# A change to a kernel

A Trainium2 kernel in Tile. Each change is traced through the code before it is run; then its result is given, and at the end why.

## The inputs

From the reference program:

~~~python
D_MODEL = 2048
BATCH = 1
SEQ = 256
DEPTH = 2
NORM_EPS = 1e-6
MIX_WIDTH = D_MODEL
CONV_CH = MIX_WIDTH // 2
CONV_K = 3
GLA_HEADS = 4
GLA_DV = (MIX_WIDTH // 2) // GLA_HEADS
GLA_DK = GLA_DV // 2
GLA_GATE_RANK = 16
GLA_GATE_TEMP = 16.0
GLA_CHUNK = 64
ATTN_HEADS = 16
ATTN_HEAD_DIM = D_MODEL // ATTN_HEADS
DILATED_GROUPS = ((128, 1), (512, 4), (2048, 16))
ATTN_BLOCK = 128
D_FF = 4 * D_MODEL
N_EVEN = (DEPTH + 1) // 2
N_ODD = DEPTH // 2
IN_SIZES = (CONV_CH, CONV_CH, CONV_CH, GLA_HEADS * GLA_DK, GLA_HEADS * GLA_DK,
            GLA_HEADS * GLA_DV, GLA_HEADS * GLA_DV, GLA_GATE_RANK)
IN_OFFSETS = tuple(int(v) for v in np.cumsum(IN_SIZES)[:-1])
IN_COLS = sum(IN_SIZES)
kernel_name = "hybrid_conv_gla_dilated_trunk"
_first_inputs = setup_inputs
_narrow_inputs = setup_inputs
~~~

The reference program's inputs, by name, type and shape:

~~~text
x: float32 [1, 256, 2048]
norm_mix_g: float32 [2, 2048]
norm_mlp_g: float32 [2, 2048]
final_norm_g: float32 [2048]
hyb_w_in: float32 [1, 2048, 6160]
conv_w: float32 [1, 3, 1024]
gla_w_gate2: float32 [1, 16, 512]
gla_b_gate: float32 [1, 512]
gla_norm_g: float32 [1, 256]
hyb_w_out: float32 [1, 2048, 2048]
attn_w_qkv: float32 [1, 2048, 6144]
attn_w_o: float32 [1, 2048, 2048]
mlp_w1: float32 [2, 2048, 8192]
mlp_w2: float32 [2, 8192, 2048]
~~~

## The kernel

This version passes the check below.

~~~python
import math
from collections import deque
from contextlib import ExitStack
import numpy as np
import concourse.bass as bass
import concourse.tile as tile
from concourse import mybir
from concourse._compat import with_exitstack
F32 = mybir.dt.float32
F32R = mybir.dt.float32r
U8 = mybir.dt.uint8
AF = mybir.ActivationFunctionType
OP = mybir.AluOpType
AX = mybir.AxisListType
P = 128
T = 256
D = 2048
NK = D // P
HEADS = 16
DH = 128
GH = 4
DK = 128
DV = 256
CONV = 1024
DFF = 8192
NCHUNK = 4
EPS = 1e-6
C_MIX0, C_MLP0, C_MIX1, C_MLP1, C_FIN = 0, 16, 32, 48, 64
C_CONV = 80
C_GLA = 104
N_VEC = 106
class Group:
    def __init__(self, src, first, n, kind, rhs, evac, korder=None):
        self.src, self.first, self.n, self.kind = src, first, n, kind
        self.rhs, self.evac, self.korder = rhs, evac, korder
        self.ps = {}
@with_exitstack
def trunk_kernel(ctx: ExitStack, tc, xin, vecs, w_in, w_gate, w_gate2, w_out, w_qkv, w_o, w1, w2,
                 cmat, dlmat, masks, out):
    nc = tc.nc
    pe, dve, act = nc.tensor, nc.vector, nc.scalar
    PSUM = bass.MemoryType.PSUM
    const = ctx.enter_context(tc.tile_pool(name="const", bufs=1))
    wts = ctx.enter_context(tc.tile_pool(name="wts", bufs=1))
    tmp = ctx.enter_context(tc.tile_pool(name="tmp", bufs=2))
    psum = ctx.enter_context(tc.tile_pool(name="psum", bufs=8, space=PSUM))
    ctx.enter_context(tc.manual_schedule())
    RAW, WB, LA = 6, 4, 3
    def bank(name):
        return psum.tile([P, 512], F32, tag="ps", name=name)
    vec = const.tile([P, N_VEC], F32, name="vec")
    cm = const.tile([P, 2, P], F32, name="cm")
    ident, cums = cm[:, 0, :], cm[:, 1, :]
    ones = const.tile([P, 1], F32, name="ones")
    x = const.tile([P, NK, T], F32, name="x")
    gpool = tc.alloc_tile_pool(name="gla", bufs=1)
    msk = gpool.tile([P, 8, P], U8, name="msk")
    wg2 = gpool.tile([P, 512], F32, name="wg2")
    ap_ = {}
    def end_gla():
        while bg:
            advance()
        gpool.release()
        ap_["p"] = ctx.enter_context(tc.tile_pool(name="att", bufs=2, reuse_waits="tile"))
        ap_["dl"] = ap_["p"].tile([P, 2, 384], F32, bufs=1, name="dl")
        act.dma_start(ap_["dl"], dlmat)
    act.dma_start(vec, vecs)
    dve.memset(ones, 1.0)
    steps = []
    def add(g):
        for i in range(g.n):
            steps.append((g, i))
    raws, his, los = {}, {}, {}
    def load(s):
        g, i = steps[s]
        raws[s] = wts.tile([P, 1024], F32, tag="raw", bufs=RAW, name=f"raw{s}")
        nc.sync.dma_start(raws[s], g.src[g.first + i])
    def split(s):
        r = raws.pop(s)
        h = his[s] = wts.tile([P, 1024], F32R, tag="wh", bufs=WB, name=f"wh{s}")
        lo = los[s] = wts.tile([P, 1024], F32R, tag="wl", bufs=WB, name=f"wl{s}")
        act.activation(h, r, AF.Copy)
        dve.tensor_tensor(lo, r, h.bitcast(F32), op=OP.subtract)
    def mm(out_, lhsT, rhs, start, stop):
        pe.matmul(out_, lhsT=lhsT, rhs=rhs, start=start, stop=stop, skip_group_check=True)
    def sub_a(g, i, j, wh, wl):
        if j not in g.ps:
            g.ps[j] = bank(f"acc{j}")
        p = g.ps[j]
        for kk in range(2):
            n = 2 * i + kk
            rhs = g.rhs(n)
            c = slice(kk * 512 + j * P, kk * 512 + (j + 1) * P)
            mm(p, wh[:, c], rhs, n == 0, False)
            mm(p[:, T:], wl[:, c], rhs[:, :T], False, n == 15)
    def sub_b(g, i, j, wh, wl):
        tt, kk = divmod(j, 2)
        if tt not in g.ps:
            g.ps[tt] = bank(f"accv{tt}")
        p = g.ps[tt]
        n = 2 * i + kk
        a = g.rhs(n)
        hi, lo = a[:, tt * P:(tt + 1) * P], a[:, T + tt * P:T + (tt + 1) * P]
        c = slice(kk * 512, (kk + 1) * 512)
        mm(p, hi, wh[:, c], n == 0, False)
        mm(p, lo, wh[:, c], False, False)
        mm(p, hi, wl[:, c], False, n == 15)
    def sub_g(g, i, j, wh, wl):
        if 0 not in g.ps:
            g.ps[0] = bank("accg")
        p = g.ps[0]
        for kk in range(2 * j, 2 * j + 2):
            n = 8 * i + kk
            rhs = g.rhs(n)
            c = slice(kk * P, (kk + 1) * P)
            mm(p, wh[:, c], rhs, n == 0, False)
            mm(p[:, T:], wl[:, c], rhs[:, :T], False, n == 15)
    bg = deque()
    def advance():
        if bg:
            gen, every = bg[0]
            if next(gen, 0) == 0:
                bg.popleft()
    def spawn(gen):
        bg.append((gen, 1))
    def zipped(gens, gap):
        gens = list(gens)
        while gens:
            for g_ in list(gens):
                if next(g_, 0) == 0:
                    gens.remove(g_)
                else:
                    yield 1
                for _ in range(gap):
                    yield 1
    xs = {}
    def scale_split(k, col):
        t = const.tile([P, 2 * T], F32R, tag=f"xs{k}", name=f"xs{k}")
        g_ = vec[:, col + k:col + k + 1]
        act.activation(t[:, :T], x[:, k, :], AF.Copy, scale=g_)
        dve.scalar_tensor_tensor(t[:, T:], x[:, k, :], g_, t[:, :T].bitcast(F32),
                                 op0=OP.mult, op1=OP.subtract)
        xs[k] = t
    ssq = {}
    def square_sum(k):
        sq = tmp.tile([P, T], F32, tag="sq", name="sq")
        if k == 0:
            ssq["a"] = const.tile([P, T], F32, tag="ssq", bufs=2, name="ssq")
            act.activation(ssq["a"], x[:, k, :], AF.Square)
        else:
            act.activation(sq, x[:, k, :], AF.Square)
            dve.tensor_tensor(ssq["a"], ssq["a"], sq, op=OP.add)
    R = {}
    def rsqrt_cols(dst, src, scale, n):
        v = tmp.tile([P, 8], F32, tag="rv", name="rv")[:, :n]
        a = tmp.tile([P, 8], F32, tag="ra", name="ra")[:, :n]
        dve.tensor_scalar(v, src, scale, EPS, op0=OP.mult, op1=OP.add)
        act.activation(a, v, AF.Sqrt)
        dve.reciprocal(dst, a)
        dve.tensor_tensor(a, dst, dst, op=OP.mult)
        dve.tensor_tensor(a, a, v, op=OP.mult)
        dve.tensor_scalar(a, a, -0.5, 1.5, op0=OP.mult, op1=OP.add)
        dve.tensor_tensor(dst, dst, a, op=OP.mult)
    def norm_factor():
        a = ssq["a"]
        p = bank("pss")
        for tt in range(2):
            pe.matmul(p[:, tt:tt + 1], lhsT=a[:, tt * P:(tt + 1) * P], rhs=ones,
                      start=True, stop=True)
        yield 1
        c = R["c"] = const.tile([P, 2], F32, tag="rc", bufs=2, name="rc")
        rsqrt_cols(c, p[:, :2], 1.0 / D, 2)
        yield 1
        yield 1
        p = bank("prb")
        for tt in range(2):
            pe.matmul(p[:, tt * P:(tt + 1) * P], lhsT=c[:, tt:tt + 1].to_broadcast([P, P]),
                      rhs=ident, start=True, stop=True)
        yield 1
        b = R["b"] = const.tile([P, T], F32, tag="rb", bufs=2, name="rb")
        act.activation(b, p[:, :T], AF.Copy)
        yield 1
    def total(p, tag="u"):
        t = tmp.tile([P, T], F32, tag="t", bufs=3, name="t")
        act.activation(t, p[:, :T], AF.Copy)
        u = tmp.tile([P, T], F32, tag=tag, bufs=4, name=tag)
        dve.tensor_tensor(u, p[:, T:], t, op=OP.add)
        return u
    def split_into(t, v):
        act.activation(t[:, :T], v, AF.Copy)
        dve.tensor_tensor(t[:, T:], v, t[:, :T].bitcast(F32), op=OP.subtract)
    later = deque()
    def flush():
        while later:
            later.popleft()()
    def residual(k, p, col=None, last=False):
        dve.tensor_tensor(x[:, k, :], x[:, k, :], p[:, :T], op=OP.add)
        dve.tensor_tensor(x[:, k, :], x[:, k, :], p[:, T:], op=OP.add)
        if col is not None:
            def rest():
                if last:
                    xf[k] = const.tile([P, T], F32, tag=f"xs{k}", name=f"xf{k}")
                    act.activation(xf[k], x[:, k, :], AF.Copy,
                                   scale=vec[:, col + k:col + k + 1])
                else:
                    scale_split(k, col)
                square_sum(k)
                if k == NK - 1 and not last:
                    spawn(norm_factor())
            later.append(rest)
    ys = {}
    def y_tile(k):
        ys[k] = const.tile([P, 2 * T], F32R, tag=f"ys{k}", name=f"ys{k}")
        return ys[k]
    gl = {}
    def evac_qk(pair):
        def f(j, p):
            if j == 0:
                gl["q", pair] = gpool.tile([P, 2, T], F32, tag="gq", bufs=2, name="gq")
                gl["k", pair] = gpool.tile([P, 2, T], F32, tag="gk", bufs=2, name="gk")
            u = total(p)
            def rest():
                if j < 2:
                    dve.scalar_tensor_tensor(gl["q", pair][:, j, :], u, DK ** -0.5, R["b"],
                                             op0=OP.mult, op1=OP.mult)
                else:
                    dve.tensor_tensor(gl["k", pair][:, j - 2, :], u, R["b"], op=OP.mult)
                    if j == 3:
                        gl["qk_done", pair] = True
            later.append(rest)
        return f
    def evac_v(store, i):
        def f(tt, p):
            if tt == 0:
                store[i] = (ap_["p"] if ap_ else gpool).tile([P, 2, 512], F32, tag="v", bufs=2, name="v")
            act.activation(store[i][:, tt, :], p, AF.Copy, scale=R["c"][:, tt:tt + 1])
        return f
    def evac_glow(j, p):
        t = total(p)
        ga = gl["ga"] = gpool.tile([32, T], F32, tag="ga", bufs=1, name="ga")
        dve.memset(ga, 1.0)
        dve.tensor_tensor(ga[:16, :], t[:16, :], R["b"][:16, :], op=OP.mult)
        spawn(gates())
    def gates():
        yield 1
        la = gl["la"] = gpool.tile([P, 2, 512], F32, tag="la", bufs=1, name="la")
        for tt in range(2):
            p = bank("pz")
            pe.matmul(p, lhsT=gl["ga"][:17, tt * P:(tt + 1) * P], rhs=wg2[:17, :],
                      start=True, stop=True)
            yield 1
            e = gpool.tile([P, 512], F32, tag="e", name="e")
            act.activation(e, p, AF.Abs)
            act.activation(e, e, AF.Exp, scale=-1.0)
            act.activation(e, e, AF.Ln, bias=1.0)
            dve.scalar_tensor_tensor(la[:, tt, :], p, 0.0, e, op0=OP.min, op1=OP.subtract)
            yield 1
    def gla_pair(pair):
        q, k = gl["q", pair], gl["k", pair]
        la = gl["la"]
        p = bank("pg")
        for h in range(2):
            for tt in range(2):
                c = (2 * pair + h) * P
                pe.matmul(p[:, h * T + tt * P:h * T + (tt + 1) * P], lhsT=la[:, tt, c:c + P],
                          rhs=cums, start=True, stop=True)
        yield 1
        G = gpool.tile([P, 2, T], F32, tag="G", name="G")
        act.activation(G.rearrange("p h t -> p (h t)"), p, AF.Copy)
        yield 1
        AT = gpool.tile([P, 4, P], F32, tag="AT", name="AT")
        dve.memset(AT, 0.0)
        off = gpool.tile([P, 2, P], F32, tag="off", name="off")
        E, W, PS = {}, {}, {}
        def halves(t, b):
            v = t.rearrange("p h (n s b) -> p (h n) s b", s=2, b=b)
            return v[:, :, 0, :], v[:, :, 1, :]
        def expo(lv):
            b = 1 << lv
            e = E[lv] = gpool.tile([P, 2, T], F32, tag="E", bufs=2, name="E")
            if b <= 64:
                g0, g1 = halves(G, b)
                e0, e1 = halves(e, b)
                mid = g0[:, :, b - 1:b].to_broadcast([P, T // b, b])
                dve.tensor_tensor(e0, mid, g0, op=OP.subtract)
                if b < 64:
                    dve.tensor_tensor(e1, g1, mid, op=OP.subtract)
                else:
                    dve.tensor_copy(e1, g1)
            else:
                for h in range(2):
                    g_, e_ = G[:, h, :], e[:, h, :]
                    dve.tensor_scalar(e_[:, 64:128], g_[:, 64:128], -1.0, g_[:, 127:128],
                                      op0=OP.mult, op1=OP.add)
                    dve.tensor_scalar(e_[:, 0:64], g_[:, 0:64], -1.0, g_[:, 63:64],
                                      op0=OP.mult, op1=OP.add)
                    dve.tensor_scalar(e_[:, 0:64], e_[:, 0:64], g_[:, 127:128], None, op0=OP.add)
                    dve.tensor_copy(e_[:, 128:192], g_[:, 128:192])
                    dve.tensor_scalar(e_[:, 192:256], g_[:, 192:256], g_[:, 191:192], None,
                                      op0=OP.add)
            act.activation(e, e, AF.Exp)
        def weigh(lv):
            b = 1 << lv
            w = W[lv] = gpool.tile([P, 2, T], F32, tag="W", bufs=2, name="W")
            e = E.pop(lv)
            for s, src in ((0, k), (1, q)):
                dve.tensor_tensor(halves(w, b)[s], halves(e, b)[s], halves(src, b)[s], op=OP.mult)
        def score(lv):
            p = PS[lv] = bank("psc")
            for h in range(2):
                if lv == 7:
                    w = W[lv]
                    pe.matmul(p[:, h * P:(h + 1) * P], lhsT=w[:, h, :P], rhs=w[:, h, P:],
                              start=True, stop=True)
                else:
                    for tt in range(2):
                        c = slice(tt * P, (tt + 1) * P)
                        l, r = (k, q) if lv < 0 else (W[lv], W[lv])
                        pe.matmul(p[:, (2 * h + tt) * P:(2 * h + tt + 1) * P], lhsT=l[:, h, c],
                                  rhs=r[:, h, c], start=True, stop=True)
        def merge(lv):
            p = PS.pop(lv)
            W.pop(lv, None)
            if lv == 7:
                act.activation(off.rearrange("p h t -> p (h t)"), p[:, :T], AF.Copy)
            else:
                m = msk[:, lv + 1, :].unsqueeze(1).to_broadcast([P, 4, P])
                dve.copy_predicated(AT, m, p.rearrange("p (b t) -> p b t", b=4))
        for st in range(-1, 11):
            if 0 <= st < 8:
                expo(st)
            if 0 <= st - 1 < 8:
                weigh(st - 1)
                yield 1
            if -1 <= st - 2 < 8:
                score(st - 2)
                yield 1
            if st == 1:
                pass
            if -1 <= st - 3 < 8:
                merge(st - 3)
                yield 1
        yield 1
        v = gl["v"][pair]
        for h in range(2):
            po = bank("po")
            for dvt in range(2):
                c = slice(h * DV + dvt * P, h * DV + (dvt + 1) * P)
                o_ = po[:, dvt * T:(dvt + 1) * T]
                mm(o_[:, :P], v[:, 0, c], AT[:, 2 * h, :], True, True)
                mm(o_[:, P:], v[:, 0, c], off[:, h, :], True, False)
                mm(o_[:, P:], v[:, 1, c], AT[:, 2 * h + 1, :], False, True)
                yield 1
            sq = gpool.tile([P, 2, T], F32, tag="E", bufs=2, name="osq")
            act.activation(sq.rearrange("p d t -> p (d t)"), po, AF.Square)
            yield 1
            yield 1
            pss = bank("pos")
            for tt in range(2):
                for dvt in range(2):
                    mm(pss[:, tt:tt + 1], sq[:, dvt, tt * P:(tt + 1) * P], ones, dvt == 0,
                       dvt == 1)
            yield 1
            rc = tmp.tile([P, 2], F32, tag="orc", name="orc")
            rsqrt_cols(rc, pss[:, :2], 1.0 / DV, 2)
            yield 1
            yield 1
            prb = bank("porb")
            for tt in range(2):
                pe.matmul(prb[:, tt * P:(tt + 1) * P], lhsT=rc[:, tt:tt + 1].to_broadcast([P, P]),
                          rhs=ident, start=True, stop=True)
            yield 1
            rb = gpool.tile([P, T], F32, tag="orb", bufs=1, name="orb")
            act.activation(rb, prb[:, :T], AF.Copy)
            y = gpool.tile([P, 2, T], F32, tag="W", bufs=2, name="oy")
            dve.tensor_tensor(y, po.rearrange("p (d t) -> p d t", d=2),
                              rb.unsqueeze(1).to_broadcast([P, 2, T]), op=OP.mult)
            for dvt in range(2):
                n = (2 * pair + h) * 2 + dvt
                dve.tensor_tensor(y[:, dvt, :], y[:, dvt, :], gl["r", n], op=OP.mult)
                split_into(y_tile(8 + n), y[:, dvt, :])
                yield 1
    def evac_r(half):
        def f(j, p):
            u = total(p)
            n = 4 * half + j
            def rest():
                r = gl["r", n] = gpool.tile([P, T], F32, tag=f"r{n}", bufs=1, name=f"r{n}")
                dve.tensor_tensor(u, u, R["b"], op=OP.mult)
                act.activation(r, u, AF.Silu)
                act.activation(r, r, AF.Copy, scale=vec[:, C_GLA + n % 2:C_GLA + n % 2 + 1])
            later.append(rest)
        return f
    cv = {}
    def evac_conv(which, half):
        def f(j, p):
            n = 4 * half + j
            if which == "c":
                t = tmp.tile([P, T], F32, tag="t", bufs=3, name="t")
                act.activation(t, p[:, :T], AF.Copy)
                u = cv[n] = gpool.tile([P, T], F32, tag=f"cc{j}", bufs=1, name=f"cc{j}")
                dve.tensor_tensor(u, p[:, T:], t, op=OP.add)
                return
            u = total(p)
            def rest_x():
                dve.tensor_tensor(u, u, cv[n], op=OP.mult)
                dve.tensor_tensor(u, u, R["b2"], op=OP.mult)
                y = cv[n]
                w = [vec[:, C_CONV + i * 8 + n:C_CONV + i * 8 + n + 1] for i in range(3)]
                dve.tensor_scalar(y, u, w[2], None, op0=OP.mult)
                for s in (1, 2):
                    dve.scalar_tensor_tensor(y[:, s:], u[:, :T - s], w[2 - s], y[:, s:],
                                             op0=OP.mult, op1=OP.add)
            def rest_b():
                dve.tensor_tensor(u, u, R["b"], op=OP.mult)
                dve.tensor_tensor(u, u, cv[n], op=OP.mult)
                split_into(y_tile(n), u)
            later.append(rest_x if which == "x" else rest_b)
        return f
    at = {}
    def evac_aqk(pair):
        def f(j, p):
            if j == 0:
                at["q", pair] = ap_["p"].tile([P, 2, T], F32, tag="gq", name="aq")
                at["k", pair] = ap_["p"].tile([P, 2, T], F32, tag="gk", name="ak")
            u = total(p)
            def rest():
                dst = at["q" if j < 2 else "k", pair][:, j % 2, :]
                dve.tensor_tensor(dst, u, R["b"], op=OP.mult)
                if j == 3:
                    spawn(zipped([head(2 * pair), head(2 * pair + 1)], 1))
            later.append(rest)
        return f
    def head(h):
        q, k = at["q", h // 2][:, h % 2, :], at["k", h // 2][:, h % 2, :]
        v = at["v"][h // 4]
        vc = slice((h % 4) * DH, (h % 4 + 1) * DH)
        slope = 2.0 ** (-8.0 * (h + 1) / HEADS)
        bias = ap_["p"].tile([P, 384], F32, tag="bias", name="bias")
        dve.scalar_tensor_tensor(bias, ap_["dl"][:, 0, :], slope, ap_["dl"][:, 1, :], op0=OP.mult, op1=OP.add)
        ps = bank("pqk")
        pe.matmul(ps[:, :P], lhsT=q[:, :P], rhs=k[:, :P], start=True, stop=True)
        pe.matmul(ps[:, P:384], lhsT=q[:, P:], rhs=k, start=True, stop=True)
        yield 1
        st = ap_["p"].tile([P, 3, P], F32, tag="st", name="st")
        sf = st.rearrange("p b t -> p (b t)")
        dve.scalar_tensor_tensor(sf, ps[:, :384], DH ** -0.5, bias, op0=OP.mult, op1=OP.add)
        nm = ap_["p"].tile([P, 3], F32, tag="nm", name="nm")
        dve.tensor_reduce(nm, st, axis=AX.X, op=OP.max, negate=True)
        dve.tensor_tensor(nm[:, 1:2], nm[:, 1:2], nm[:, 2:3], op=OP.min)
        z = ap_["p"].tile([P, 2], F32, tag="z", name="z")
        act.activation(sf[:, :P], sf[:, :P], AF.Exp, bias=nm[:, 0:1], accum_out=z[:, 0:1])
        act.activation(sf[:, P:], sf[:, P:], AF.Exp, bias=nm[:, 1:2], accum_out=z[:, 1:2])
        yield 1
        dve.reciprocal(z, z)
        dve.tensor_scalar(sf[:, :P], sf[:, :P], z[:, 0:1], None, op0=OP.mult)
        dve.tensor_scalar(sf[:, P:], sf[:, P:], z[:, 1:2], None, op0=OP.mult)
        yield 1
        pt = bank("ppt")
        for b in range(3):
            pe.transpose(pt[:, b * P:(b + 1) * P], st[:, b, :], ident)
        yield 1
        pT = ap_["p"].tile([P, 384], F32, tag="pT", name="pT")
        act.activation(pT, pt[:, :384], AF.Copy)
        yield 1
        po = bank("pao")
        mm(po[:, :T], v[:, 0, vc], pT[:, :T], True, False)
        mm(po[:, P:T], v[:, 1, vc], pT[:, T:], False, True)
        yield 1
        y = y_tile(h)
        split_into(y, po[:, :T])
        yield 1
    hs = {}
    def evac_h(i):
        def f(j, p):
            u = total(p)
            n = 4 * i + j
            def rest():
                dve.tensor_tensor(u, u, R["b"], op=OP.mult)
                dve.scalar_tensor_tensor(u, u, 0.0, u, op0=OP.max, op1=OP.mult)
                hs[n] = const.tile([P, 2 * T], F32R, tag=f"ys{n}", name=f"hs{n}")
                split_into(hs[n], u)
            later.append(rest)
        return f
    xf = {}
    def add_mlp(layer, col, last=False):
        per = DFF // NCHUNK // 512
        for c in range(NCHUNK):
            for i in range(per):
                g = (layer * NCHUNK + c) * per + i
                add(Group(w1, g * 8, 8, "a", lambda n: xs[n], evac_h(i)))
            for i in range(4):
                g = (layer * NCHUNK + c) * 4 + i
                fin = c == NCHUNK - 1
                add(Group(w2, g * 8, 8, "a", lambda n: hs[n],
                          lambda j, p, i=i, fin=fin: residual(
                              4 * i + j, p, col if fin else None, last and fin)))
    YORDER = [0, 1, 2, 3, 8, 9, 10, 11, 12, 13, 14, 15, 4, 5, 6, 7]
    gl["v"], at["v"] = {}, {}
    X = lambda n: xs[n]
    triggers = {}
    add(Group(w_in, 0, 8, "a", X, evac_r(0)))
    add(Group(w_in, 8, 8, "a", X, evac_r(1)))
    add(Group(w_gate, 0, 2, "g", X, evac_glow))
    for pair in range(2):
        add(Group(w_in, 16 + 16 * pair, 8, "a", X, evac_qk(pair)))
        add(Group(w_in, 24 + 16 * pair, 8, "b", X, evac_v(gl["v"], pair)))
        triggers[len(steps)] = lambda pair=pair: spawn(zipped([gla_pair(pair)], 1))
    for half in range(2):
        for i, which in enumerate("cxb"):
            add(Group(w_in, 48 + 8 * (3 * half + i), 8, "a", X, evac_conv(which, half)))
    for i in range(4):
        add(Group(w_out, 8 * i, 8, "a", lambda n: ys[YORDER[n]],
                  lambda j, p, i=i: residual(4 * i + j, p, C_MLP0)))
    triggers[len(steps)] = end_gla
    add_mlp(0, C_MIX1)
    for quad in range(4):
        add(Group(w_qkv, 24 * quad, 8, "b", X, evac_v(at["v"], quad)))
        for s in range(2):
            add(Group(w_qkv, 24 * quad + 8 + 8 * s, 8, "a", X, evac_aqk(2 * quad + s)))
    for i in range(4):
        add(Group(w_o, 8 * i, 8, "a", lambda n: ys[n],
                  lambda j, p, i=i: residual(4 * i + j, p, C_MLP1)))
    add_mlp(1, C_FIN, last=True)
    for i in range(8):
        nc.sync.dma_start(x[:, 2 * i:2 * i + 2, :], xin[:, 2 * i:2 * i + 2, :])
        if i < RAW:
            load(i)
    act.dma_start(cm, cmat)
    act.dma_start(wg2[:17, :], w_gate2)
    for i in range(2):
        m = gpool.tile([P, 2, T], F32, tag="E", bufs=2, name="mload")
        mf = m.rearrange("p h t -> p (h t)")
        act.dma_start(mf, masks[:, 512 * i:512 * (i + 1)])
        dve.tensor_copy(msk[:, 4 * i:4 * i + 4, :].rearrange("p m t -> p (m t)"), mf)
    for s in range(LA):
        for k in (2 * s, 2 * s + 1):
            scale_split(k, C_MIX0)
        split(s)
        load(s + RAW)
    for k in range(2 * LA, NK):
        scale_split(k, C_MIX0)
    for k in range(NK):
        square_sum(k)
    def first_norm():
        yield from norm_factor()
        b2 = R["b2"] = const.tile([P, T], F32, name="rb2")
        dve.tensor_tensor(b2, R["b"], R["b"], op=OP.mult)
        yield 1
    spawn(first_norm())
    SUB = {"a": (sub_a, 4), "b": (sub_b, 4), "g": (sub_g, 4)}
    for s, (g, i) in enumerate(steps):
        if s in triggers:
            flush()
            triggers[s]()
        if s + LA < len(steps):
            split(s + LA)
        if s + LA + RAW < len(steps):
            load(s + LA + RAW)
        f, n = SUB[g.kind]
        wh, wl = his.pop(s), los.pop(s)
        for j in range(n):
            f(g, i, j, wh, wl)
            flush()
            if i == g.n - 1:
                if g.kind == "a":
                    g.evac(j, g.ps.pop(j))
                elif g.kind == "b" and j % 2 == 1:
                    g.evac(j // 2, g.ps.pop(j // 2))
                elif g.kind == "g" and j == n - 1:
                    g.evac(0, g.ps.pop(0))
            advance()
    flush()
    while bg:
        advance()
    for _ in norm_factor():
        pass
    for k in range(NK):
        eng = nc.gpsimd if k % 4 == 3 else dve
        eng.tensor_tensor(xf[k], xf[k], R["b"], op=OP.mult)
        nc.sync.dma_start(out[:, k, :], xf[k])
def _blocks(w):
    n = w.shape[1] // 512
    return np.ascontiguousarray(
        w.reshape(8, 2, P, n, 512).transpose(3, 0, 2, 1, 4)).reshape(n * 8, P, 1024)
def _constants():
    i = np.arange(P)
    cm = np.zeros((P, 2, P), np.float32)
    cm[:, 0] = np.eye(P)
    cm[:, 1] = ((i[:, None] <= i[None, :]) & (i[:, None] // 64 == i[None, :] // 64)) / 16.0
    dl = np.zeros((P, 2, 3, P), np.float32)
    for b, (q0, k0) in enumerate(((0, 0), (P, 0), (P, P))):
        d = (q0 + i)[:, None] - (k0 + i)[None, :]
        n = (d >= 0) * ((d <= 128) * 1 + (d % 4 == 0) * 1 + (d % 16 == 0) * 1)
        dl[:, 0, b] = np.where(n > 0, -d, 0)
        dl[:, 1, b] = np.where(n > 0, np.log(np.maximum(n, 1)), -1e30)
    m = np.zeros((P, 8, P), np.float32)
    m[:, 0] = np.eye(P)
    for lv in range(7):
        b = 1 << lv
        same = i[:, None] // (2 * b) == i[None, :] // (2 * b)
        m[:, lv + 1] = same & ((i[:, None] // b) % 2 == 0) & ((i[None, :] // b) % 2 == 1)
    return cm, dl.reshape(P, 2, 384), m.reshape(P, 1024)
def _layout(x, norm_mix_g, norm_mlp_g, final_norm_g, hyb_w_in, conv_w, gla_w_gate2, gla_b_gate,
            gla_norm_g, hyb_w_out, attn_w_qkv, attn_w_o, mlp_w1, mlp_w2):
    f = lambda a: np.asarray(a)
    col = lambda v: f(v).reshape(-1, P).T
    a = {}
    a["xin"] = np.ascontiguousarray(f(x)[0].T.reshape(NK, P, T).transpose(1, 0, 2))
    a["vecs"] = np.ascontiguousarray(np.concatenate(
        [col(norm_mix_g[0]), col(norm_mlp_g[0]), col(norm_mix_g[1]), col(norm_mlp_g[1]),
         col(final_norm_g), col(conv_w[0][0]), col(conv_w[0][1]), col(conv_w[0][2]),
         col(gla_norm_g[0])], axis=1))
    w = f(hyb_w_in[0])
    ab, ac, ax, q, k, v, r, g = np.split(w, np.cumsum([1024] * 3 + [512] * 2 + [1024] * 2), axis=1)
    parts = [r]
    for pr in range(2):
        c = slice(pr * 256, pr * 256 + 256)
        parts += [q[:, c], k[:, c], v[:, pr * 512:pr * 512 + 512]]
    for h in range(2):
        c = slice(h * 512, h * 512 + 512)
        parts += [ac[:, c], ax[:, c], ab[:, c]]
    a["w_in"] = _blocks(np.concatenate(parts, axis=1))
    gp = np.zeros((2, P, 8, P), np.float32)
    gp[..., :16] = g.reshape(2, 8, P, 16).transpose(0, 2, 1, 3)
    a["w_gate"] = gp.reshape(2, P, 1024)
    a["w_gate2"] = np.concatenate([f(gla_w_gate2[0]), f(gla_b_gate[0])[None]], axis=0)
    wo = f(hyb_w_out[0]).reshape(NK, P, D)
    a["w_out"] = _blocks(wo[[0, 1, 2, 3, 8, 9, 10, 11, 12, 13, 14, 15, 4, 5, 6, 7]].reshape(D, D))
    w = f(attn_w_qkv[0])
    parts = []
    for quad in range(4):
        parts.append(w[:, 4096 + quad * 512:4096 + quad * 512 + 512])
        for s in range(2):
            c = quad * 512 + s * 256
            parts += [w[:, c:c + 256], w[:, 2048 + c:2048 + c + 256]]
    a["w_qkv"] = _blocks(np.concatenate(parts, axis=1))
    a["w_o"] = _blocks(f(attn_w_o[0]))
    a["w1"] = np.concatenate([_blocks(f(mlp_w1[l])) for l in range(2)])
    a["w2"] = np.concatenate([_blocks(f(mlp_w2[l]).reshape(NCHUNK, D, D)[c])
                              for l in range(2) for c in range(NCHUNK)])
    a["cmat"], a["dlmat"], a["masks"] = _constants()
    return a
_ORDER = ["xin", "vecs", "w_in", "w_gate", "w_gate2", "w_out", "w_qkv", "w_o", "w1", "w2",
          "cmat", "dlmat", "masks"]
def kernel(**inputs):
    import concourse.bacc as bacc
    from concourse.bass_utils import run_bass_kernel_spmd
    nc = bacc.Bacc("TRN2", target_bir_lowering=False, num_devices=1)
    arrays = {n: np.ascontiguousarray(v) for n, v in _layout(**inputs).items()}
    aps = {n: nc.dram_tensor(n, arrays[n].shape, mybir.dt.from_np(arrays[n].dtype),
                             kind="ExternalInput").ap() for n in _ORDER}
    out = nc.dram_tensor("out_dram", (P, NK, T), F32, kind="ExternalOutput").ap()
    with tile.TileContext(nc) as tc:
        trunk_kernel(tc, **aps, out=out)
    r = run_bass_kernel_spmd(nc, [arrays], core_ids=[0])
    o = r.results[0]["out_dram"]
    return np.ascontiguousarray(o.transpose(2, 1, 0)).reshape(1, T, D)
~~~

## The check

Each version is built for the chip and then run in the instruction-level simulator with its race detector on. The run must end, and the outputs must be finite and agree with the reference within bounds. A version can fail by a data race, a semaphore race, a deadlock, NaN or inf, wrong values, a read of memory that it has not written, or a refusal by the build. The simulator fills memory that was never written with NaN and refuses most reads of bytes that still belong to an earlier tile. Tile gives a tile its slot at its first write; tiles of one tag take their slots in the order in which the code first writes them, while other ready work may be reordered; a deadlock over slots is found when the kernel is built.

## Change 1, to the kernel above

~~~diff
--- before.py
+++ after.py
@@ -45,7 +45,7 @@
     tmp = ctx.enter_context(tc.tile_pool(name="tmp", bufs=2))
     psum = ctx.enter_context(tc.tile_pool(name="psum", bufs=8, space=PSUM))
     ctx.enter_context(tc.manual_schedule())
-    RAW, WB, LA = 6, 4, 3
+    RAW, WB, LA = 4, 5, 4
     def bank(name):
         return psum.tile([P, 512], F32, tag="ps", name=name)
     vec = const.tile([P, N_VEC], F32, name="vec")
@@ -115,24 +115,20 @@
             c = slice(kk * P, (kk + 1) * P)
             mm(p, wh[:, c], rhs, n == 0, False)
             mm(p[:, T:], wl[:, c], rhs[:, :T], False, n == 15)
-    bg = deque()
+    bg = []
+    clock = [0]
     def advance():
-        if bg:
-            gen, every = bg[0]
-            if next(gen, 0) == 0:
-                bg.popleft()
-    def spawn(gen):
-        bg.append((gen, 1))
-    def zipped(gens, gap):
-        gens = list(gens)
-        while gens:
-            for g_ in list(gens):
-                if next(g_, 0) == 0:
-                    gens.remove(g_)
+        clock[0] += 1
+        for item in bg:
+            if item[1] <= clock[0]:
+                wait = next(item[0], None)
+                if wait is None:
+                    bg.remove(item)
                 else:
-                    yield 1
-                for _ in range(gap):
-                    yield 1
+                    item[1] = clock[0] + wait
+                return
+    def spawn(gen, after=1):
+        bg.append([gen, clock[0] + after])
     xs = {}
     def scale_split(k, col):
         t = const.tile([P, 2 * T], F32R, tag=f"xs{k}", name=f"xs{k}")
@@ -170,8 +166,7 @@
         yield 1
         c = R["c"] = const.tile([P, 2], F32, tag="rc", bufs=2, name="rc")
         rsqrt_cols(c, p[:, :2], 1.0 / D, 2)
-        yield 1
-        yield 1
+        yield 7
         p = bank("prb")
         for tt in range(2):
             pe.matmul(p[:, tt * P:(tt + 1) * P], lhsT=c[:, tt:tt + 1].to_broadcast([P, P]),
@@ -199,20 +194,23 @@
         if col is not None:
             def rest():
                 if last:
-                    xf[k] = const.tile([P, T], F32, tag=f"xs{k}", name=f"xf{k}")
-                    act.activation(xf[k], x[:, k, :], AF.Copy,
+                    if k == 0:
+                        fp = ctx.enter_context(
+                            tc.tile_pool(name="fin", bufs=1, reuse_waits="tile"))
+                        xf["x"] = fp.tile([P, NK, T], F32, name="xf")
+                    act.activation(xf["x"][:, k, :], x[:, k, :], AF.Copy,
                                    scale=vec[:, col + k:col + k + 1])
                 else:
                     scale_split(k, col)
                 square_sum(k)
                 if k == NK - 1 and not last:
-                    spawn(norm_factor())
+                    spawn(norm_factor(), 15)
             later.append(rest)
     ys = {}
     def y_tile(k):
         ys[k] = const.tile([P, 2 * T], F32R, tag=f"ys{k}", name=f"ys{k}")
         return ys[k]
-    gl = {}
+    gl = {"ended": 0}
     def evac_qk(pair):
         def f(j, p):
             if j == 0:
@@ -240,15 +238,14 @@
         ga = gl["ga"] = gpool.tile([32, T], F32, tag="ga", bufs=1, name="ga")
         dve.memset(ga, 1.0)
         dve.tensor_tensor(ga[:16, :], t[:16, :], R["b"][:16, :], op=OP.mult)
-        spawn(gates())
+        spawn(gates(), 4)
     def gates():
-        yield 1
         la = gl["la"] = gpool.tile([P, 2, 512], F32, tag="la", bufs=1, name="la")
         for tt in range(2):
             p = bank("pz")
             pe.matmul(p, lhsT=gl["ga"][:17, tt * P:(tt + 1) * P], rhs=wg2[:17, :],
                       start=True, stop=True)
-            yield 1
+            yield 2
             e = gpool.tile([P, 512], F32, tag="e", name="e")
             act.activation(e, p, AF.Abs)
             act.activation(e, e, AF.Exp, scale=-1.0)
@@ -256,6 +253,8 @@
             dve.scalar_tensor_tensor(la[:, tt, :], p, 0.0, e, op0=OP.min, op1=OP.subtract)
             yield 1
     def gla_pair(pair):
+        while gl["ended"] < pair:
+            yield 1
         q, k = gl["q", pair], gl["k", pair]
         la = gl["la"]
         p = bank("pg")
@@ -264,10 +263,10 @@
                 c = (2 * pair + h) * P
                 pe.matmul(p[:, h * T + tt * P:h * T + (tt + 1) * P], lhsT=la[:, tt, c:c + P],
                           rhs=cums, start=True, stop=True)
-        yield 1
+        yield 2
         G = gpool.tile([P, 2, T], F32, tag="G", name="G")
         act.activation(G.rearrange("p h t -> p (h t)"), p, AF.Copy)
-        yield 1
+        yield 2
         AT = gpool.tile([P, 4, P], F32, tag="AT", name="AT")
         dve.memset(AT, 0.0)
         off = gpool.tile([P, 2, P], F32, tag="off", name="off")
@@ -329,18 +328,17 @@
         for st in range(-1, 11):
             if 0 <= st < 8:
                 expo(st)
+            yield 1
+            if -1 <= st - 2 < 8:
+                score(st - 2)
+            yield 1
             if 0 <= st - 1 < 8:
                 weigh(st - 1)
-                yield 1
+            yield 2
             if -1 <= st - 2 < 8:
-                score(st - 2)
-                yield 1
-            if st == 1:
-                pass
-            if -1 <= st - 3 < 8:
-                merge(st - 3)
-                yield 1
-        yield 1
+                merge(st - 2)
+            yield 1
+        yield 3
         v = gl["v"][pair]
         for h in range(2):
             po = bank("po")
@@ -353,8 +351,7 @@
                 yield 1
             sq = gpool.tile([P, 2, T], F32, tag="E", bufs=2, name="osq")
             act.activation(sq.rearrange("p d t -> p (d t)"), po, AF.Square)
-            yield 1
-            yield 1
+            yield 4
             pss = bank("pos")
             for tt in range(2):
                 for dvt in range(2):
@@ -363,13 +360,12 @@
             yield 1
             rc = tmp.tile([P, 2], F32, tag="orc", name="orc")
             rsqrt_cols(rc, pss[:, :2], 1.0 / DV, 2)
-            yield 1
-            yield 1
+            yield 8
             prb = bank("porb")
             for tt in range(2):
                 pe.matmul(prb[:, tt * P:(tt + 1) * P], lhsT=rc[:, tt:tt + 1].to_broadcast([P, P]),
                           rhs=ident, start=True, stop=True)
-            yield 1
+            yield 2
             rb = gpool.tile([P, T], F32, tag="orb", bufs=1, name="orb")
             act.activation(rb, prb[:, :T], AF.Copy)
             y = gpool.tile([P, 2, T], F32, tag="W", bufs=2, name="oy")
@@ -380,6 +376,7 @@
                 dve.tensor_tensor(y[:, dvt, :], y[:, dvt, :], gl["r", n], op=OP.mult)
                 split_into(y_tile(8 + n), y[:, dvt, :])
                 yield 1
+        gl["ended"] += 1
     def evac_r(half):
         def f(j, p):
             u = total(p)
@@ -428,7 +425,7 @@
                 dst = at["q" if j < 2 else "k", pair][:, j % 2, :]
                 dve.tensor_tensor(dst, u, R["b"], op=OP.mult)
                 if j == 3:
-                    spawn(zipped([head(2 * pair), head(2 * pair + 1)], 1))
+                    (spawn(head(2 * pair), 4), spawn(head(2 * pair + 1), 5))
             later.append(rest)
         return f
     def head(h):
@@ -451,18 +448,18 @@
         z = ap_["p"].tile([P, 2], F32, tag="z", name="z")
         act.activation(sf[:, :P], sf[:, :P], AF.Exp, bias=nm[:, 0:1], accum_out=z[:, 0:1])
         act.activation(sf[:, P:], sf[:, P:], AF.Exp, bias=nm[:, 1:2], accum_out=z[:, 1:2])
-        yield 1
+        yield 2
         dve.reciprocal(z, z)
         dve.tensor_scalar(sf[:, :P], sf[:, :P], z[:, 0:1], None, op0=OP.mult)
         dve.tensor_scalar(sf[:, P:], sf[:, P:], z[:, 1:2], None, op0=OP.mult)
-        yield 1
+        yield 5
         pt = bank("ppt")
         for b in range(3):
             pe.transpose(pt[:, b * P:(b + 1) * P], st[:, b, :], ident)
         yield 1
         pT = ap_["p"].tile([P, 384], F32, tag="pT", name="pT")
         act.activation(pT, pt[:, :384], AF.Copy)
-        yield 1
+        yield 3
         po = bank("pao")
         mm(po[:, :T], v[:, 0, vc], pT[:, :T], True, False)
         mm(po[:, P:T], v[:, 1, vc], pT[:, T:], False, True)
@@ -505,7 +502,7 @@
     for pair in range(2):
         add(Group(w_in, 16 + 16 * pair, 8, "a", X, evac_qk(pair)))
         add(Group(w_in, 24 + 16 * pair, 8, "b", X, evac_v(gl["v"], pair)))
-        triggers[len(steps)] = lambda pair=pair: spawn(zipped([gla_pair(pair)], 1))
+        triggers[len(steps)] = lambda pair=pair: spawn(gla_pair(pair), 6)
     for half in range(2):
         for i, which in enumerate("cxb"):
             add(Group(w_in, 48 + 8 * (3 * half + i), 8, "a", X, evac_conv(which, half)))
@@ -547,7 +544,7 @@
         b2 = R["b2"] = const.tile([P, T], F32, name="rb2")
         dve.tensor_tensor(b2, R["b"], R["b"], op=OP.mult)
         yield 1
-    spawn(first_norm())
+    spawn(first_norm(), 15)
     SUB = {"a": (sub_a, 4), "b": (sub_b, 4), "g": (sub_g, 4)}
     for s, (g, i) in enumerate(steps):
         if s in triggers:
@@ -575,10 +572,15 @@
         advance()
     for _ in norm_factor():
         pass
-    for k in range(NK):
-        eng = nc.gpsimd if k % 4 == 3 else dve
-        eng.tensor_tensor(xf[k], xf[k], R["b"], op=OP.mult)
-        nc.sync.dma_start(out[:, k, :], xf[k])
+    xf = xf["x"]
+    for i in (3, 0, 1, 2):
+        c = slice(4 * i, 4 * i + 4)
+        eng = nc.gpsimd if i == 3 else dve
+        eng.tensor_tensor(xf[:, c, :], xf[:, c, :],
+                          R["b"].unsqueeze(1).to_broadcast([P, 4, T]), op=OP.mult)
+    for i in range(4):
+        c = slice(4 * i, 4 * i + 4)
+        nc.sync.dma_start(out[:, c, :], xf[:, c, :])
 def _blocks(w):
     n = w.shape[1] // 512
     return np.ascontiguousarray(
~~~

### Trace

1. The hunks, in order.
- `RAW, WB, LA = 4, 5, 4`: rotation of tags raw, wh, wl.
- `bg` becomes a list of `[gen, due]` with a `clock`; `zipped` goes.
- `norm_factor`: `yield 7` before `prb`.
- `residual`: the last norm writes one `[P, NK, T]` tile in a new pool "fin"; `norm_factor` is spawned after 15.
- `gl = {"ended": 0}`; new waits in `gates`; a gate and new waits in `gla_pair`.
- The level loop of `gla_pair` becomes expo, score, weigh, merge(st - 2).
- `head`: spawned separately after 4 and 5, with new waits.
- Triggers: `gla_pair` after 6; `first_norm` after 15.
- Tail: four multiplies and four stores on slices of the new tile.

2. Weight rotation. The preamble loads raws 0..3. For s=0..3 it then runs `split(s)` and `load(s + RAW)`, giving raws 4..7. Step 0 runs split(4) into the fifth wh/wl slot, then load(8), which takes the slot of raw 4, just split. Step 1 runs split(5), taking the slot of wh 0, whose matmuls were issued in step 0. At step s the live wh tiles are s..s+4, five in five slots; the live raws are s+5..s+8, four in four. The guards stop both at the end. Does any wait point forward? No: each slot's last reader precedes the new write. Space: before 6+4+4 = 14 tiles, after 4+5+5 = 14 tiles of 4096 B. Equal.

3. Scheduler. `advance` resumes the first due item, then returns, so `bg.remove(item)` never disturbs a continuing loop. Could an item yield None while alive? Every yield is a positive number, so `None` means exhausted. `end_gla` keeps calling `advance`, which raises `clock`, so each due time is reached. `zipped` had two callers, both replaced; `deque` still serves `later`.

4. First norm. Spawned at clock 0, it runs pss at 15, rsqrt at 16, prb at 23, `R["b"]` at 24, `R["b2"]` at 25. The first `evac_r` occurs in step 7, j=0 (28 advances before), and its `rest` flushes at j=1, clock 29. All written by then. `evac_glow` reads `R["b"]` at clock 71. Closed.

5. Later norms. After `w_out`, the trigger's `flush()` spawns the norm and `end_gla` drains it before the MLP. After MLP 0 the last `rest` flushes at step 0, j=0 of the V group, clock C: `R["c"]` at C+16, `R["b"]` at C+24, while `evac_v` for tt=0 comes in step 7, j=1, at C+29. After `w_o`, `evac_h` first reads `R["b"]` at C+29 against C+24. Could the heads of the last pair delay that norm? They end within `w_o`'s first group (step 8). `ssq["a"]` is not replaced until the next residual pass, so the delayed read still gets this norm's sums.

6. Gates and GLA timing. `gates` is spawned at 71 and first runs at 75; la halves are written at 77 and 80. Pair 0 triggers at step 34, clock 136, and starts at 142. Its waits sum to 2+2, then 12×5 = 60, then 3, then 2×19 = 38, total 105, so it ends at 247. Pair 1 triggers at step 50, clock 200, and from 206 polls `gl["ended"] < pair`. Does polling starve pair 0? Pair 0 stands first in `bg`. After `gl["ended"] += 1` pair 1 begins at 248 and ends near 353. `w_out` starts at step 98, clock 392, and reads `ys[8..15]` after that. G, AT and off have one slot each, and the gate keeps the pairs from interleaving over them.

7. Level loop.
- st=-1: none of the four fires.
- st=0: expo(0) only.
- st=1: expo(1), score(-1) from k and q, weigh(0), merge(-1).
- st=2: expo(2), score(0), weigh(1), merge(0).
- st=8: score(6), weigh(7), merge(6).
- st=9: score(7), merge(7), which fills off. st=10: nothing.

Does score ever need a W not yet made? score(st-2) follows weigh(st-2) of the previous trip. W has two slots: weigh(st-1) takes the slot of W[st-3], scored one trip earlier. E has two: expo(st) takes that of E[st-2], consumed by weigh at st-1. merge pops `PS[lv]` set in the same trip. AT is memset before its first predicated copy. The later "osq" and "oy" tiles take E and W slots after every level has been read.

8. Heads. With spawn clock S, head 1 runs A at S+4, B at S+5, C at S+7, D at S+12, E at S+13, F at S+16, G at S+17, end S+18. Head 2 runs A at S+6, B at S+8, C at S+10, D at S+15, E at S+19, F at S+22, G at S+23, end S+24. Suspicion: is `ys[15]` written before `w_o` reads it? Pair 7 spawns in `w_o` step 0, j=0. The 23rd advance falls in step 5, j=2; `ys[14]` and `ys[15]` are first read in step 7. Pair spacing is at least 32 advances, so at most two heads are live and the two-slot tags bias, st, nm, z and pT suffice. q, k and v have two slots, with replacement one quad or pair later.

9. PSUM. A group of kind "a" holds four banks for up to 32 advances. GLA holds one psc, or po with pos or porb: two. Two heads hold at most one each. One norm bank may be added: 4+2+1 = 7 of 8. Deadlock would need eight banks with later readers; merge now comes before the next score, so one psc is live instead of two. Distinct live tiles have distinct banks, so no bank conflict arises between them.

10. Pool "fin". It opens when k=0 of the last residual pass is flushed, `w2`'s final chunk, whose group i=0, j=0 comes first, so `xf["x"]` exists before k=1. Size 16×256×4 = 16384 B. Is there room? The gla pool held about 52 KiB: r 8, v 8, gq, gk, la, E, W and cc 4 each, wg2, e, G and AT 2 each, and five of 1 (msk, ga, off, orb and rounding). Att takes about 28 KiB: v 8, gq 4, gk 4, dl, bias, st and pT 3 each. 28+16 = 44, under the region the passing code already occupied. The old gla bytes below fin: every gla access was issued before `gpool.release()`, and the pool asks `reuse_waits="tile"`, the argument att uses for the same region. The pool joins `ctx` after att, so it closes first.

11. Tail. Each `xf["x"][:, k, :]` is written by ACT for k=0..15; the final `flush()` precedes the last one's reader. `R["b"].unsqueeze(1).to_broadcast([P, 4, T])` is `[P, 4, T]`, as is the slice. GpSimd takes k=12..15, all SBUF, so its lack of PSUM access is not met. The Trainium skill's SBUF page says a DVE instruction with two SBUF inputs and a GpSimd op reading SBUF contend by blocking; that costs time only. DVE slices and the GpSimd slice are disjoint. Each store reads a slice after its multiply through tracked dependencies. The rebinding `xf = xf["x"]` follows the last `rest`.

12. Weighing. No fault was met. The riskiest access is `w_o` reading `ys[15]`, closed by S+23 against step 7. Next is fin over freed gla bytes, closed by the release and `reuse_waits="tile"`; how the builder handles a second late pool is the remaining doubt. The forecast is a pass.

Verdict before the run: it passes the check (chance of passing: 89 in 100).

### Result

The version passed the check.

## Why change 1 passed

A near version deadlocked:

~~~text
DeadlockException: Deadlock detected!
Tile AT_1663 (needed by I-1664, InstMemset from kernel.py::269) is waiting for a slot of tag 'AT' (without tag= or offset=, a tile's tag is its name) of pool 'gla' (bufs=1); all of that tag's slots are held by AT_1155.
Tile raw62_1693 (needed by I-1694, InstDMACopy from kernel.py::77) is waiting for a slot of tag 'raw' of pool 'wts' (bufs=4); all of that tag's slots are held by raw58_1567, raw59_1593, raw60_1620, raw61_1653.
If the tiles on a line above must be live at the same time, raise bufs= for their tag or give some of them another tag.
  line 653, in kernel: with tile.TileContext(nc) as tc:
~~~

From that version to this one:

~~~diff
--- before.py
+++ after.py
@@ -211,5 +211,5 @@
         ys[k] = const.tile([P, 2 * T], F32R, tag=f"ys{k}", name=f"ys{k}")
         return ys[k]
-    gl = {}
+    gl = {"ended": 0}
     def evac_qk(pair):
         def f(j, p):
@@ -254,4 +254,6 @@
             yield 1
     def gla_pair(pair):
+        while gl["ended"] < pair:
+            yield 1
         q, k = gl["q", pair], gl["k", pair]
         la = gl["la"]
@@ -375,4 +377,5 @@
                 split_into(y_tile(8 + n), y[:, dvt, :])
                 yield 1
+        gl["ended"] += 1
     def evac_r(half):
         def f(j, p):
~~~

The tightest place is the single slot of tags `AT`, `off` and `G` shared by the two GLA pairs. Pair 0 starts at clock 142 and, by its waits of 105, ends at 247. Pair 1 is due at 206. `while gl["ended"] < pair: yield 1` holds it until `gl["ended"] += 1`, so its first work comes at 248, after pair 0's last read of `AT`.

Without those lines, by hand count, pair 1 issues `dve.memset(AT, 0.0)` at clock 214. Pair 0's second head reads `AT[:, 2 * h, :]` and `AT[:, 2 * h + 1, :]` only from 228. The memset then stands in VectorE's order before pair 0's `rsqrt_cols`, on which pair 0's later matmuls depend, yet it needs the slot those matmuls release. The message says this: `AT_1663`, needed by the `InstMemset`, waits for a slot held by `AT_1155`. The second line fits: load 62 comes one step after the memset and needs raw 58's slot, whose subtraction in `split` likely sits behind the memset.

The rule, from the code and the message: under `manual_schedule()`, a one-slot tile's new first write must not be ordered ahead of work that the old tile's remaining readers need. Deadlock was found while building, so that version never reached a chip.

The trace in hindsight. The forecast was right. Step 6 decided it: the counts 142, 247, 248 and 353 hold, as does "the gate keeps the pairs from interleaving over them".

Three statements are false. Step 6: "from 206 polls"; pair 0 is due at 206 as well and stands first in `bg`, so pair 1 first polls at 207. Step 8: "with replacement one quad or pair later"; with two slots, a slot is taken again two quads or two pairs later. Step 10: "five of 1 (msk, ga, off, orb and rounding)"; only four 1 KiB tiles exist, and 40 + 8 + 4 = 52 KiB, where five would give 53. None of them affects the outcome.

Step 12 names `ys[15]` as the riskiest access; the near version's run points to `AT`. The result settles the doubt in step 12 about the late "fin" pool: it builds and passes in the simulator. It settles nothing about the chip.

To carry over. When a change lets generators that share one-slot tags run concurrently, compare the clock of the second one's first write with the first one's last read, and look for a gate between them.
